# A change to a kernel

A Trainium2 kernel in Tile. Each change is traced through the code before it is run; then its result is given, and at the end why.

## The inputs

From the reference program:

~~~python
D_MODEL = 1024
BATCH = 1
SEQ = 1024
DEPTH = 1
GRID_W = 64
CTX_LEN = 256
LRU_WIDTH = 1280
LRU_BLOCKS = 16
LRU_BLOCK = LRU_WIDTH // LRU_BLOCKS
LRU_CONV = 4
LRU_C = 8.0
RWKV_HEAD = 64
RWKV_WIDTH = 1024
RWKV_HEADS = RWKV_WIDTH // RWKV_HEAD
LORA_W = 64
LORA_A = 64
LORA_G = 160
RWKV_IN = 3 * RWKV_WIDTH + 2 * LORA_W + 2 * LORA_A + LORA_G
N_IN = 2 * LRU_WIDTH + RWKV_IN + 2 * D_MODEL
D_FF = ((8 * D_MODEL // 3 + 255) // 256) * 256
RMS_EPS = 1e-6
GN_EPS = 64e-5
L2_EPS = 1e-12
kernel_name = 'hybrid_rglru_rwkv7_prefix_block'
~~~

The reference program's inputs, by name, type and shape:

~~~text
x: float32 [1, 1024, 1024]
c: float32 [1, 1024]
ctx: float32 [1, 256, 1024]
c_ctx: float32 [1024]
norm_mix_g: float32 [1, 1024]
norm_ffn_g: float32 [1, 1024]
w_mod: float32 [1, 1024, 6144]
b_mod: float32 [1, 6144]
w_in: float32 [1, 1024, 8096]
lru_conv_w: float32 [1, 2, 4, 1280]
lru_conv_b: float32 [1, 2, 1280]
lru_wa: float32 [1, 2, 16, 80, 80]
lru_ba: float32 [1, 2, 1280]
lru_wx: float32 [1, 2, 16, 80, 80]
lru_bx: float32 [1, 2, 1280]
lru_lambda: float32 [1, 2, 1280]
w_o_lru: float32 [1, 1280, 1024]
rwkv_mu: float32 [1, 2, 3488]
rwkv_w0: float32 [1, 2, 1024]
rwkv_w2: float32 [1, 2, 64, 1024]
rwkv_a0: float32 [1, 2, 1024]
rwkv_a2: float32 [1, 2, 64, 1024]
rwkv_g2: float32 [1, 160, 1024]
rwkv_k_k: float32 [1, 1024]
rwkv_k_a: float32 [1, 1024]
rwkv_r_k: float32 [1, 16, 64]
rwkv_ln_g: float32 [1, 1024]
rwkv_ln_b: float32 [1, 1024]
w_o_rwkv: float32 [1, 1024, 1024]
w_out: float32 [1, 1024, 1024]
w_ffn_in: float32 [1, 1024, 5632]
w_ffn_out: float32 [1, 2816, 1024]
norm_final_g: float32 [1024]
~~~

## The kernel

This version passes the check below. Parts that the changes do not touch are left out, as marked.

~~~python
import math
from contextlib import ExitStack
import concourse.bass as bass
import concourse.tile as tile
from concourse import mybir
from concourse._compat import with_exitstack
F32 = mybir.dt.float32
F32R = mybir.dt.float32r
AF = mybir.ActivationFunctionType
ALU = mybir.AluOpType
AX = mybir.AxisListType
PSUM = bass.MemoryType.PSUM
DRAM = bass.MemoryType.DRAM
P = 128
D = 1024
KD = D // P
SEQ = 1024
CTX = 256
T = SEQ + CTX
GRID_W = 64
ROWS = SEQ // GRID_W
LRU = 1280
LBLK = 16
LB = 80
NH = 16
DFF = 2816
KF = DFF // P
LORA_G2 = 32
C0 = math.exp(-0.5)
NEGC0 = -C0
RMS_EPS = 1e-6
GN_EPS = 64e-5
L2_EPS = 1e-12
SEGS = ((0, 512), (512, 512), (1024, 256))
UX0, UY0, R0, K0, V0, WD0, AD0, GD0, GL0, GR0 = 0, 10, 20, 28, 36, 44, 45, 46, 47, 55
class Ctx:
    pass
def bcast(ap, axis, n):
    a = ap.unsqueeze(axis)
    shape = list(a.shape)
    shape[axis] = n
    return a.to_broadcast(shape)
def split(nc, hi, lo, src, eng=None):
    if eng is None:
        nc.scalar.copy(hi, src)
    else:
        eng.tensor_copy(hi, src)
    nc.vector.tensor_tensor(lo, src, hi.bitcast(F32), ALU.subtract)
def load_split(k, src, n, tag):
    nc = k.nc
    raw = k.wpool.tile([P, n], F32, name="wraw_" + tag, tag="wraw", bufs=k.wbufs[0])
    nc.sync.dma_start(raw, src)
    hi = k.wpool.tile([P, n], F32R, name="whi_" + tag, tag="whi", bufs=k.wbufs[1])
    lo = k.wpool.tile([P, n], F32R, name="wlo_" + tag, tag="wlo", bufs=k.wbufs[1])
    split(nc, hi, lo, raw)
    return hi, lo
def mm3(nc, out, wh, wl, xh, xl, first, last):
    nc.tensor.matmul(out, wh, xh, start=first, stop=False)
    nc.tensor.matmul(out, wh, xl, start=False, stop=False)
    nc.tensor.matmul(out, wl, xh, start=False, stop=last)
def rstd_all(k, pool, psum, src, n, tag, bufs=2):
    nc = k.nc
    sq = pool.tile([P, KD, n], F32, name="sq_" + tag, tag="sq", bufs=bufs)
    nc.scalar.activation(sq, src, AF.Square)
    ss = psum.tile([P, 512], F32, name="ss_" + tag, tag="ss", bufs=2)
    for kk in range(KD):
        nc.tensor.matmul(ss[:, 0:n], k.ones, sq[:, kk], start=(kk == 0), stop=(kk == KD - 1))
    rt = pool.tile([P, n], F32, name="rt_" + tag, tag="rt", bufs=2)
    nc.scalar.activation(rt, ss[:, 0:n], AF.Sqrt, bias=k.eps_rms, scale=1.0 / D)
    rs = pool.tile([P, n], F32, name="rs_" + tag, tag="rstd", bufs=5)
    nc.vector.reciprocal(rs, rt)
    return rs
def modulated(k, pool, src, rs, n, gs, sh, hi, lo, tag):
    nc = k.nc
    for kk in range(KD):
        t = pool.tile([P, n], F32, name=f"mt_{tag}_{kk}", tag="mt", bufs=4)
        nc.vector.scalar_tensor_tensor(t, src[:, kk], gs[:, kk:kk + 1], rs, ALU.mult, ALU.mult)
        nc.scalar.activation(hi[:, kk], t, AF.Identity, bias=sh[:, kk:kk + 1])
        nc.vector.scalar_tensor_tensor(lo[:, kk], t, sh[:, kk:kk + 1], hi[:, kk].bitcast(F32), ALU.add, ALU.subtract)
def adaln_pe(k, pool, psum, t, cs):
    nc = k.nc
    wm = pool.tile([P, 2, D], F32, name=f"wm{t}", tag="wm", bufs=2)
    nc.sync.dma_start(wm, k.A["w_mod"][t:t + 2].rearrange("t p f -> p t f"))
    ps = psum.tile([P, 2, 2], F32, name=f"psmod{t}", tag="psmod", bufs=2)
    for i in range(2):
        for kk in range(KD):
            nc.tensor.matmul(ps[:, i], wm[:, i, kk * P:(kk + 1) * P], k.csil[:, kk], start=(kk == 0), stop=(kk == KD - 1))
    nc.vector.tensor_tensor(k.modv[:, t:t + 2], ps, bcast(k.bmod[:, t:t + 2], 2, 2), ALU.add)
def adaln_dve(k, pool, csb, t, cs):
    nc = k.nc
    wm = pool.tile([P, 2, D], F32, name=f"wmt{t}", tag="wmt", bufs=2)
    nc.sync.dma_start(wm, k.A["w_modT"][t - 8:t - 6].rearrange("t p f -> p t f"))
    for i in range(2):
        for c in cs:
            scr = pool.tile([P, D], F32, name=f"scr{t}_{i}_{c}", tag="scr", bufs=1)
            nc.vector.scalar_tensor_tensor(scr, wm[:, i], 1.0, csb[:, c], ALU.mult, ALU.mult, accum_out=k.modv[:, t + i, c:c + 1])
    for c in cs:
        nc.vector.tensor_tensor(k.modv[:, t:t + 2, c], k.modv[:, t:t + 2, c], k.bmod[:, t:t + 2], ALU.add)
def silu_rows(k, pool):
    csb = pool.tile([P, 2, D], F32, name="csb")
    k.nc.sync.dma_start(csb, bcast(k.A["c_rows"], 0, P))
    k.nc.scalar.activation(csb, csb, AF.Silu)
    return csb
def small(k, name, shape, pool=None):
    t = (pool or k.cpool).tile(shape, F32, name="c_" + name)
    k.nc.sync.dma_start(t, k.A[name])
    return t
def phase0(k):
# ... lines 109 to 115 left out
    k.ones = k.cpool.tile([P, P], F32, name="ones")
    nc.gpsimd.memset(k.ones, 1.0)
    k.eps_rms = k.cpool.tile([P, 1], F32, name="eps_rms")
    nc.gpsimd.memset(k.eps_rms, RMS_EPS)
    k.csil = k.cpool.tile([P, KD, 2], F32, name="csil")
    nc.scalar.activation(k.csil, cc, AF.Silu)
    k.modv = k.cpool.tile([P, 48, 2], F32, name="modv")
def phase0_h(k):
    nc, A = k.nc, k.A
    with k.tc.tile_pool(name="p0", bufs=1) as pool, k.tc.tile_pool(name="ps0", bufs=1, space=PSUM) as ps:
        csb = silu_rows(k, pool)
        xs, rs = [], []
        for s in range(5):
            xt = pool.tile([P, KD, 256], F32, name=f"xt{s}")
            nc.sync.dma_start(xt, A["ctxT"] if s == 4 else A["xT"][:, :, s * 256:(s + 1) * 256])
            xs.append(xt)
            if s < 4:
                adaln_pe(k, pool, ps, 2 * s, (0, 1))
                adaln_dve(k, pool, csb, 8 + 2 * s, (0, 1))
        for s in range(5):
            rs.append(rstd_all(k, pool, ps, xs[s], 256, f"x{s}", 1))
        gs = k.cpool.tile([P, 2, KD], F32, name="gs_mix")
        sh = k.cpool.tile([P, 2, KD], F32, name="sh_mix")
# ... lines 139 to 144 left out
def inproj(k, m, ps, has_ctx, mt=P, src=None):
    nc = k.nc
    src = k.A["w_in"][m] if src is None else src
    outs = [(ps.tile([P, 512], F32, name=f"pin{m}_{c}", tag="in", bufs=4)[0:mt, 0:w], c, w) for c, w in SEGS[0:3 if has_ctx else 2]]
    for f in range(2):
        n = KD // 2 * mt
        raw = k.wpool.tile([P, n], F32, name=f"wraw{m}_{f}", tag="wraw", bufs=2)
        nc.sync.dma_start(raw, src[:, f * n:(f + 1) * n])
        hi = k.wpool.tile([P, n], F32R, name=f"whi{m}_{f}", tag="whi", bufs=3)
        lo = k.wpool.tile([P, n], F32R, name=f"wlo{m}_{f}", tag="wlo", bufs=3)
        split(nc, hi, lo, raw)
        for o, c, w in outs:
            for kk in range(4):
                kg = f * 4 + kk
                mm3(nc, o, hi[:, kk * mt:(kk + 1) * mt], lo[:, kk * mt:(kk + 1) * mt],
                    k.hhi[:, kg, c:c + w], k.hlo[:, kg, c:c + w], kg == 0, kg == KD - 1)
    return outs
def phase_ux(k):
    nc = k.nc
    with k.tc.tile_pool(name="pux", bufs=2) as pool, k.tc.tile_pool(name="psux", bufs=2, space=PSUM) as ps, \
            k.tc.tile_pool(name="pl1", bufs=1) as k.lpool1, k.tc.tile_pool(name="plru", bufs=2) as lp:
        lru_consts(k)
        bg = lru_blocks(k, lp, ps)
        done = 0
        for m in range(10):
            outs = inproj(k, UX0 + m, ps, True)
            u = pool.tile([P, T], F32, name=f"ux{m}", tag="ux")
            ul = u[:, 0:SEQ].rearrange("p (r c) -> p r c", c=GRID_W)
            for q in range(2):
                nc.scalar.copy(ul[:, :, 32 * q:32 * q + 32], outs[q][0].rearrange("p (c r) -> p r c", r=ROWS))
            nc.scalar.copy(u[:, SEQ:T], outs[2][0])
            nc.sync.dma_start(k.ux_d[m * P:(m + 1) * P, :], u)
            while done < 13 * (m * P // LB):
                next(bg, None)
                done += 1
        for m in range(10):
            u = pool.tile([P, SEQ], F32, name=f"uy{m}", tag="ux")
            for o, c, w in inproj(k, UY0 + m, ps, False):
                nc.scalar.copy(u[:, c:c + w], o)
            nc.sync.dma_start(k.uy_d[m * P:(m + 1) * P, :], u)
            while done < 13 * 14 + 26 * (m + 1) // 10:
                next(bg, None)
                done += 1
        for _ in bg:
            pass
def lru_consts(k):
    nc = k.nc
    n = [LB, LBLK, 2]
    k.lcw = small(k, "lru_conv_w", [LB, LBLK, 2, 4], k.lpool1)
    k.lcb = small(k, "lru_conv_b", n, k.lpool1)
    k.lba = small(k, "lru_ba", n, k.lpool1)
    k.lbx = small(k, "lru_bx", n, k.lpool1)
    lam = small(k, "lru_lambda", n, k.lpool1)
    w = [k.lpool1.tile(n, F32, name=f"lt{i}") for i in range(5)]
    ab, e, s, s2, p = w
    nc.scalar.activation(ab, lam, AF.Abs)
    nc.scalar.activation(e, ab, AF.Exp, scale=-1.0)
    nc.vector.tensor_scalar(s, e, 2.0, None, ALU.add)
    nc.vector.reciprocal(s2, s)
    nc.vector.tensor_tensor(s, e, s2, ALU.mult)
    nc.vector.tensor_tensor(s2, s, s, ALU.mult)
    nc.vector.memset(p, 1.0 / 17.0)
    for j in range(7, -1, -1):
        nc.vector.tensor_tensor(p, p, s2, ALU.mult)
        nc.vector.tensor_scalar(p, p, 1.0 / (2 * j + 1), None, ALU.add)
    nc.vector.tensor_tensor(p, p, s, ALU.mult)
    nc.vector.tensor_scalar(ab, lam, -1.0, 0.0, ALU.mult, ALU.max)
    k.cpos = k.lpool1.tile(n, F32, name="cpos")
    nc.vector.scalar_tensor_tensor(k.cpos, p, 2.0, ab, ALU.mult, ALU.add)
    nc.vector.tensor_scalar(k.cpos, k.cpos, 8.0, None, ALU.mult)
    k.cneg = k.lpool1.tile(n, F32, name="cneg")
    nc.vector.tensor_scalar(k.cneg, k.cpos, -1.0, None, ALU.mult)
UPAD = 3 + CTX + 3 + SEQ + 3
UQ = CTX + 3 + SEQ
def lru_blocks(k, pool, ps):
    nc = k.nc
    ups = [k.lpool1.tile([LB, UPAD], F32, name=f"upad{i}") for i in range(2)]
    for u in ups:
        nc.gpsimd.memset(u[:, 0:3], 0.0)
        nc.gpsimd.memset(u[:, 3 + CTX:6 + CTX], 0.0)
        nc.gpsimd.memset(u[:, UPAD - 3:UPAD], 0.0)
    def load(n):
        up = ups[n % 2]
        rows = slice(n * LB, (n + 1) * LB)
        nc.sync.dma_start(up[:, 3:3 + CTX], k.ux_d[rows, SEQ:T])
        nc.sync.dma_start(up[:, 6 + CTX:6 + CTX + SEQ], k.ux_d[rows, 0:SEQ])
        gw = pool.tile([LB, 2, 2, LB], F32, name=f"gw{n}", tag="gw")
        nc.sync.dma_start(gw, k.A["lru_w"][n])
        return up, gw
    nxt = load(0)
    for n in range(LBLK):
        up, gw = nxt
        rows = slice(n * LB, (n + 1) * LB)
        st = lambda nm, d: pool.tile([LB, UQ], F32, name=f"{nm}{n}_{d}", tag=nm)
        sc = lambda v, d: v[:, n, d:d + 1]
        xcs, gts, as_, ss = [], [], [], []
        for d in range(2):
            xc = st("lxc", d)
            tap = lambda j: up[:, j:j + UQ] if d == 0 else up[:, 6 - j:6 - j + UQ]
            nc.scalar.activation(xc, tap(3), AF.Identity, bias=sc(k.lcb, d), scale=k.lcw[:, n, d, 3:4])
            for j in range(3):
                nc.vector.scalar_tensor_tensor(xc, tap(j), k.lcw[:, n, d, j:j + 1], xc, ALU.mult, ALU.add)
            xcs.append(xc)
            yield
        if n + 1 < LBLK:
            nxt = load(n + 1)
        for d in range(2):
            gt = []
            for g in range(2):
                pg = ps.tile([LB, 1536], F32, name=f"pg{n}_{d}_{g}", tag="pg", bufs=1)
                for o in range(0, UQ, 512):
                    w = min(512, UQ - o)
                    nc.tensor.matmul(pg[:, o:o + w], gw[:, g, d], xcs[d][:, o:o + w], start=True, stop=True)
                t = st("lg%d" % g, d)
                nc.scalar.activation(t, pg[:, 0:UQ], AF.Sigmoid, bias=sc(k.lba if g == 0 else k.lbx, d))
                gt.append(t)
                yield
            gts.append(gt)
        for d in range(2):
            r, gi = gts[d]
            a = st("la", d)
            nc.scalar.activation(a, r, AF.Exp, scale=sc(k.cneg, d))
            nc.scalar.activation(r, r, AF.Tanh, scale=sc(k.cpos, d))
            nc.vector.tensor_tensor(gi, gi, xcs[d], ALU.mult)
            s = xcs[d]
            nc.scalar.activation(s, a, AF.Square)
            nc.vector.scalar_tensor_tensor(s, s, 1.0, r, ALU.add, ALU.mult)
            as_.append(a)
            yield
        hs = []
        for d in range(2):
            s, a, h = xcs[d], as_[d], gts[d][0]
            nc.scalar.activation(s, s, AF.Sqrt)
            nc.vector.tensor_tensor(s, s, gts[d][1], ALU.mult)
            yield
            c0, l0 = slice(0, CTX), slice(CTX + 3, UQ)
            if d == 0:
                nc.vector.tensor_tensor_scan(h[:, c0], a[:, c0], s[:, c0], 0.0, ALU.mult, ALU.add)
                nc.vector.tensor_tensor_scan(h[:, l0], a[:, l0], s[:, l0], h[:, CTX - 1:CTX], ALU.mult, ALU.add)
            else:
                rv = lambda v, q: v[:, q][:, ::-1]
                nc.vector.tensor_tensor_scan(rv(h, c0), rv(a, c0), rv(s, c0), 0.0, ALU.mult, ALU.add)
                nc.vector.tensor_tensor_scan(rv(h, l0), rv(a, l0), rv(s, l0), h[:, 0:1], ALU.mult, ALU.add)
            hs.append(h)
            yield
        ho = gts[0][1]
        v = lambda h: h[:, CTX + 3:UQ].rearrange("p (r c) -> p r c", c=GRID_W)
        nc.vector.tensor_tensor(ho[:, 0:SEQ].rearrange("p (c r) -> p r c", r=ROWS), v(hs[0]), v(hs[1]), ALU.add)
        nc.sync.dma_start(k.lru_d[rows, :], ho[:, 0:SEQ])
        yield
def shift(k, pool, outs, m, mt, tag, bufs=1):
    nc = k.nc
    n = T if len(outs) == 3 else SEQ
    z = pool.tile([mt, n], F32, name=f"z{m}", tag=tag, bufs=bufs)
    mu = k.mu[:, m] if m < 27 else k.mu2
    cm = k.cmu[:, m:m + 1] if m < 27 else k.cmu2
    for p, o, w in outs:
        nc.scalar.activation(z[:, o:o + w], p, AF.Identity, scale=cm[0:mt])
    for p, o, w in outs:
        r = min(w, SEQ - 1) if o == 0 else w - 1
        l = 0 if o == 512 else 1
        for x, y, c in ((slice(o + 1, o + 1 + r), slice(0, r), 0), (slice(o + l - 1, o + w - 1), slice(l, w), 1)):
            nc.vector.scalar_tensor_tensor(z[:, x], p[:, y], mu[0:mt, c:c + 1], z[:, x], ALU.mult, ALU.add)
    return z
def a2_consts(k):
# ... lines 310 to 312 left out
    for n, mu, sh in (("cmu", k.mu, [P, 27]), ("cmu2", k.mu2, [LORA_G2, 1])):
        c = k.c2pool.tile(sh, F32, name=n)
# ... lines 315 to 322 left out
    k.ka1 = k.c2pool.tile([P, KD], F32, name="ka1")
# ... lines 324 to 326 left out
def kk_norm(k, pool, ps, zk, j):
    nc = k.nc
    sq = pool.tile([P, T], F32, name=f"ksq{j}", tag="ksq", bufs=1)
    nc.scalar.activation(sq, zk, AF.Square, scale=k.kk_k[:, j:j + 1])
    ss = ps.tile([P, 10, 2], F32, name=f"kss{j}", tag="aux")
    for t in range(10):
        nc.tensor.matmul(ss[:, t], sq[:, t * P:(t + 1) * P], k.blk2, start=True, stop=True)
    rt = pool.tile([P, 10, 2], F32, name=f"krt{j}", tag="krt", bufs=1)
    nc.scalar.activation(rt, ss, AF.Sqrt)
    nc.vector.tensor_scalar(rt, rt, L2_EPS, None, ALU.max)
    rr = pool.tile([P, 10, 2], F32, name=f"krr{j}", tag="krr", bufs=1)
    nc.vector.reciprocal(rr, rt)
    rx = pool.tile([P, 10, 2, 64], F32, name=f"krx{j}", tag="ksq", bufs=1)
    nc.scalar.copy(rx, bcast(rr, 3, 64))
    kk = pool.tile([P, T], F32, name=f"kk{j}", tag="kk", bufs=1)
    for o, n in SEGS:
        pb = ps.tile([P, 512], F32, name=f"kpb{j}_{o}", tag="aux")
        for t in range(n // P):
            nc.tensor.transpose(pb[:, t * P:(t + 1) * P], rx[:, o // P + t].rearrange("p a b -> p (a b)"), k.ident)
        nc.vector.scalar_tensor_tensor(kk[:, o:o + n], zk[:, o:o + n], k.kk_k[:, j:j + 1], pb[:, 0:n], ALU.mult, ALU.mult)
    return kk
def v_rows(k, pool, ps, zv, j):
    nc = k.nc
    vt = pool.tile([P, 10, P], F32, name=f"vt{j}", tag="ksq", bufs=1)
    for o, n in SEGS:
        nt = n // P
        pv = ps.tile([P, 4, P], F32, name=f"pv{j}_{o}", tag="aux")
        for t in range(nt):
            nc.tensor.transpose(pv[:, t], zv[:, o + t * P:o + (t + 1) * P], k.ident)
        nc.scalar.copy(vt[:, o // P:o // P + nt], pv[:, 0:nt])
    nc.sync.dma_start(k.v_d.rearrange("(t p) c -> p t c", p=P)[:, :, j * P:(j + 1) * P], vt)
WSEGS = (1024, 0, 256, 512, 768)
def wkv_operands(k, pool, ps, zr, zk, kk, j):
    nc = k.nc
    cs = slice(j * P, (j + 1) * P)
    n = 256
    k.bc = pool.tile([P, 32, 16, 2], F32, name=f"bc{j}", tag="bc", bufs=1)
    for o in WSEGS:
        lat = o < SEQ
        s0 = o // 64
        sl = slice(o, o + n)
        tl = lambda nm, d, b=None: pool.tile([P, n], F32, name=f"{nm}{j}_{o}_{d}", tag=nm, bufs=b)
        Gs, as_ = [], []
        for d in range(2):
            G = k.gpad[d][k.gturn % 2]
            lo_, hi_ = (0, 64) if d == 0 else (1, 65)
            rs = slice(d * 64, d * 64 + 64)
            pz = ps.tile([P, 2, n], F32, name=f"pz{j}_{o}_{d}", tag="aux")
            nc.tensor.matmul(pz[:, 0], k.w2[rs, cs], k.wdT[rs, sl], start=True, stop=True)
            nc.tensor.matmul(pz[:, 1], k.a2[rs, cs], k.adT[rs, sl], start=True, stop=True)
            nc.scalar.activation(G[:, :, lo_:hi_], pz[:, 0].rearrange("p (a b) -> p a b", b=64), AF.Sigmoid, bias=k.w0[:, d, j:j + 1])
            a = tl("av", d)
            nc.scalar.activation(a, pz[:, 1], AF.Sigmoid, bias=k.a0[:, d, j:j + 1])
            f = G.rearrange("p a b -> p (a b)")
            if d == 0:
                nc.vector.tensor_tensor_scan(f[:, ::-1], k.reset[:, 1:261][:, ::-1], f[:, ::-1], 0.0, ALU.mult, ALU.add)
            else:
                nc.vector.tensor_tensor_scan(f, k.reset[:, 0:260], f, 0.0, ALU.mult, ALU.add)
            Gs.append(G)
            as_.append(a)
        k.gturn += 1
        kds, kms = [], []
        for d in range(2):
            G, a = Gs[d], as_[d]
            ex, inc = (slice(1, 65), slice(0, 64)) if d == 0 else (slice(0, 64), slice(1, 65))
            ep = tl("ep", d)
            nc.scalar.activation(ep.rearrange("p (a b) -> p a b", b=64), G[:, :, ex], AF.Exp, scale=NEGC0)
            em = pool.tile([P, 4, 65], F32, name=f"em{j}_{o}_{d}", tag="em")
            nc.scalar.activation(em, G, AF.Exp, scale=C0)
            nc.scalar.activation(k.pdec[:, d, s0:s0 + 4, j], G[:, :, 0 if d == 0 else 64], AF.Exp, scale=NEGC0)
            kd = tl("kd%d" % d, d, 1)
            nc.vector.tensor_scalar(kd, a, k.ka[:, j:j + 1], k.ka1[:, j:j + 1], ALU.mult, ALU.add)
            nc.vector.tensor_tensor(kd, kd, zk[:, sl], ALU.mult)
            kds.append(kd)
            kb = pool.tile([P, 4, 2, 2, 32], F32, name=f"kb{j}_{o}_{d}", tag="kb")
            kr = pool.tile([P, 4, 2, 2, 32], F32, name=f"kr{j}_{o}_{d}", tag="kr")
            c16 = lambda t: t.rearrange("p (a b) -> p a b", b=32)
            o16 = lambda t, x: t[:, :, :, x].rearrange("p e c s -> p (e c) s")
            nc.vector.tensor_tensor(o16(kb, 0), c16(kd), c16(ep), ALU.mult)
            nc.vector.scalar_tensor_tensor(a, kk[:, sl], -1.0, a, ALU.mult, ALU.mult)
            nc.vector.tensor_tensor(o16(kb, 1), c16(a), c16(ep), ALU.mult)
            s3 = lambda t: t.rearrange("p (e c s) -> p e c s", c=2, s=32)
            e3 = lambda w: em[:, :, w].rearrange("p e (c s) -> p e c s", s=32)
            nc.vector.tensor_tensor(kr[:, :, :, 1], s3(kk[:, sl]), e3(inc), ALU.mult)
            if lat:
                nc.vector.tensor_tensor(kr[:, :, :, 0], s3(zr[:, sl]), e3(ex), ALU.mult)
            else:
                nc.gpsimd.memset(o16(kr, 0), 0.0)
            for h in range(2):
                nc.sync.dma_start(k.kr_d[d, s0:s0 + 4, :, 2 * j + h].rearrange("e p f -> p e f"),
                                  kr[64 * h:64 * h + 64].rearrange("p e c x s -> p e (c x s)"))
            km = pool.tile([P, 4, 2, P], F32, name=f"km{j}_{o}_{d}", tag="km")
            pt = ps.tile([P, 4, P], F32, name=f"pkt{j}_{o}_{d}", tag="aux")
            for e in range(4):
                nc.tensor.transpose(pt[:, e], kb[:, e].rearrange("p c x s -> p (c x s)"), k.ident)
            nc.scalar.copy(km[:, :, :, 0:64], pt.rearrange("p e (h i) -> p e h i", h=2))
            kms.append((km, kb, kr))
        pm = ps.tile([P, 2, 2, 4, 64], F32, name=f"pm{j}_{o}", tag="pm", bufs=1)
        fl = lambda t, h, e, c: t[64 * h:64 * h + 64, e, c].rearrange("p x s -> p (x s)")
        for d, (km, kb, kr) in enumerate(kms):
            for c in range(2):
                for e in range(4):
                    for h in range(2):
                        nc.tensor.matmul(pm[64 * c:64 * c + 64, h, d, e], fl(kb, h, e, c), fl(kr, h, e, c), start=True, stop=True)
            for c in range(2):
                g = slice(64 * d + 32 * c, 64 * d + 32 * c + 32)
                dst = k.bc[g, :, s0:s0 + 4] if lat else k.bcc[g, :, j % 4]
                nc.scalar.copy(dst.rearrange("s t e h -> s h e t"), pm[64 * c + 32:64 * c + 64, :, d, :, 32:64])
            nc.vector.tensor_tensor(km[:, :, :, 64:P].rearrange("p e h t -> p h e t"), pm[:, :, d], bcast(bcast(k.msk[:, d], 1, 4), 1, 2), ALU.mult)
            nc.sync.dma_start(k.kbm_d[d, s0:s0 + 4, :, 2 * j:2 * j + 2].rearrange("e p h f -> p e (h f)"), km.rearrange("p e h f -> p e (h f)"))
        if lat:
            nc.vector.tensor_tensor(kds[0], kds[0], kds[1], ALU.add)
            nc.vector.tensor_tensor(kds[0], kds[0], zr[:, sl], ALU.mult)
            pbn = ps.tile([P, 2, 2], F32, name=f"pbn{j}_{o}", tag="aux")
            for t in range(2):
                nc.tensor.matmul(pbn[:, t], kds[0][:, t * P:(t + 1) * P], k.rkblk[:, j], start=True, stop=True)
            nc.vector.tensor_copy(k.bonus[:, o // P:o // P + 2, j], pbn)
        yield
def wkv_inverse(k, pool, bc, j, ctx):
    nc = k.nc
    nm = f"{j}_{int(ctx)}"
    X = pool.tile([P, 32, 32], F32, name="X" + nm, tag="X", bufs=1)
    nc.gpsimd.memset(X, 0.0)
    nc.gpsimd.memset(X.rearrange("p a b -> p (a b)")[:, ::33], 1.0)
    bpt = pool.tile([P, 32, 32], F32, name="bp" + nm, tag="bp", bufs=1)
    nc.vector.transpose(bpt[0:64], bc[0:64])
    nc.vector.transpose(bpt[64:P, :, ::-1], bc[64:P, ::-1, :])
    yield
    for t in range(31):
        m = 31 - t
        tmp = pool.tile([P, 256], F32, name=f"it{nm}_{t}", tag="itmp", bufs=2)
# ... lines 458 to 460 left out
        if t % 8 == 7:
            yield
    xo = pool.tile([P, 32, 32], F32, name="xo" + nm, tag="bp", bufs=1)
    xv = xo.rearrange("p v t -> p t v")
    nc.vector.transpose(xv[0:64], X[0:64])
    nc.vector.transpose(xv[64:P, ::-1, :], X[64:P, :, ::-1])
    for g in range(4):
# ... lines 468 to 474 left out
        else:
            nc.sync.dma_start(k.x_d[d, :, 0:16, c, 2 * j:2 * j + 2].rearrange("p e h t -> p e (h t)"), src.rearrange("p (e h) t -> p e (h t)", h=2))
    yield
def phase_a2(k):
    nc = k.nc
    with k.tc.tile_pool(name="pa2c", bufs=1) as cp, k.tc.tile_pool(name="pa2", bufs=2) as pool, \
            k.tc.tile_pool(name="psa2", bufs=2, space=PSUM) as ps:
        k.c2pool = cp
        a2_consts(k)
        k.pdec = cp.tile([P, 2, 20, KD], F32, name="pdec")
        k.reset = cp.tile([P, 261], F32, name="reset")
        nc.gpsimd.memset(k.reset, 1.0)
        nc.gpsimd.memset(k.reset[:, ::65], 0.0)
        k.gpad, k.gturn = [], 0
        for d in range(2):
            g = [cp.tile([P, 4, 65], F32, name=f"gpad{d}_{i}") for i in range(2)]
            for t in g:
                nc.gpsimd.memset(t[:, :, (64 if d == 0 else 0):][:, :, 0:1], 0.0)
            k.gpad.append(g)
        k.msk = cp.tile([P, 2, 64], F32, name="msk")
        nc.sync.dma_start(k.msk, k.A["wkv_mask"])
        for n in ("w2", "a2"):
            t = cp.tile([P, D], F32, name="l" + n)
            nc.sync.dma_start(t, k.A["rwkv_" + n])
            setattr(k, n, t)
        k.bcc = cp.tile([P, 32, 4, 4, 2], F32, name="bcc")
        z = shift(k, cp, inproj(k, WD0, ps, True), WD0 - R0, P, "wdT")
        nc.scalar.activation(z, z, AF.Tanh)
        k.wdT = z
        k.adT = shift(k, cp, inproj(k, AD0, ps, True), AD0 - R0, P, "adT")
        for m, mt, src, dst in ((GD0, P, None, k.gd_d[0:P]), (28 + R0 - 1, LORA_G2, k.A["w_gd2"], k.gd_d[P:P + LORA_G2])):
            z = shift(k, pool, inproj(k, m, ps, False, mt, src), m - R0, mt, "zr", 1)
            nc.scalar.activation(z, z, AF.Sigmoid)
            nc.sync.dma_start(dst, z)
        fl = lambda b: b.rearrange("p t a b -> p t (a b)")
        def gates():
            for m, dst, i in [(GL0 + i, k.gl_d, i) for i in range(8)] + [(GR0 + i, k.gr_d, i) for i in range(8)]:
                for po, c, w in inproj(k, m, ps, False):
                    o = pool.tile([P, 512], F32, name=f"ev{m}_{c}", tag="ev")
                    nc.scalar.activation(o, po, AF.Sigmoid)
                    nc.sync.dma_start(dst[i * P:(i + 1) * P, c:c + w], o)
                yield
        gate = gates()
        invs = []
        def turn(n):
            for _ in range(n):
                while invs and next(invs[0], 0) == 0:
                    invs.pop(0)
        for j in range(KD):
            zk = shift(k, pool, inproj(k, K0 + j, ps, True), K0 + j - R0, P, "zk", 1)
            zr = shift(k, pool, inproj(k, R0 + j, ps, False), j, P, "zr", 1)
            kk = kk_norm(k, pool, ps, zk, j)
            for i, _ in enumerate(wkv_operands(k, pool, ps, zr, zk, kk, j)):
                if i in (0, 2):
                    next(gate, None)
                if i == 1:
                    zv = shift(k, pool, inproj(k, V0 + j, ps, True), V0 + j - R0, P, "zv")
                    v_rows(k, pool, ps, zv, j)
                if i == 0 and j % 4 == 3:
                    invs.append(wkv_inverse(k, pool, k.bcc.rearrange("p t a b c -> p t (a b c)"), j, True))
                turn(2)
            turn(100)
            invs.append(wkv_inverse(k, pool, fl(k.bc), j, False))
            turn(1)
        turn(100)
        nc.sync.dma_start(k.pd_d, k.pdec.rearrange("p d e j -> p (d e j)"))
def interleave(main, nmain, bg, nbg):
    done = 0
    for i, _ in enumerate(main):
        while done < nbg * (i + 1) // nmain:
            next(bg, None)
            done += 1
    for _ in bg:
        pass
NU = 2 * NH
NSTEP = 40
NRING = 3
ORDER = ([8, 9] + list(range(8)), [9, 8] + list(range(7, -1, -1)))
def wkv_setup(k):
    nc, bp = k.nc, k.bp
    z = lambda n, sh: bp.tile(sh, F32, name=n)
# ... lines 556 to 559 left out
    for t in k.xbd:
        nc.gpsimd.memset(t, 0.0)
    k.pb = z("pb", [64, 2, 2, 20, KD])
    nc.sync.dma_start(k.pb.rearrange("p h d e j -> p h (d e j)"), k.pd_d.rearrange("(h p) f -> p h f", p=64))
    k.xc = {}
    k.tvu = None
def chunk(s, d):
    return ORDER[d][s // 4], (s % 4 if d == 0 else 3 - s % 4)
def new_tvu(k, s):
    nc = k.nc
    ts = []
    for a in range(2):
        t = k.bpool.tile([P, 2, 8, 64], F32, name=f"tvu{s}_{a}", tag=f"tvu{a}", bufs=3)
        for d in range(2):
            b, c = chunk(s, d)
            r0 = b * P + c * 32
            nc.sync.dma_start(t[64:96, d].rearrange("p h i -> p (h i)"), k.v_d[r0:r0 + 32, a * 512:a * 512 + 512])
        ts.append(t)
    return ts
def wkv_load(k, s):
    nc = k.nc
    sk = k.skx[s % NRING]
    if s % 4 == 0:
        xc = k.bpool.tile([P, 4, 2, 4, 32], F32, name=f"xc{s}", tag="xc", bufs=2)
        for g in range(4):
# ... lines 585 to 587 left out
            for a in range(2):
                nc.sync.dma_start(xc[32 * g:32 * g + 32, :, a].rearrange("p n v t -> p n (v t)"), src[:, :, a])
        k.xc[s // 4] = xc
    for d in range(2):
        b, c = chunk(s, d)
        sc, ci = b * 2 + c // 2, c % 2
        ds = slice(d * NH, (d + 1) * NH)
        nc.sync.dma_start(sk[0:64, ds, 64:P], k.kr_d[d, sc].rearrange("p h (c f) -> p h c f", c=2)[:, :, ci])
        nc.sync.dma_start(sk[64:P, ds].rearrange("p h f -> p (h f)"), k.kbm_d[d, sc, 64 * ci:64 * ci + 64].rearrange("p h f -> p (h f)"))
def wkv_chain(k, s):
    nc, pool, ps = k.nc, k.bpool, k.psb
    lat = s >= 8
    if k.tvu is None:
        k.tvu = new_tvu(k, s)
        for t in k.tvu:
            nc.vector.memset(t[0:64], 0.0)
    tvu = k.tvu
    sk = k.skx[s % NRING]
    nxt = new_tvu(k, s + 1) if s + 1 < NSTEP else None
    xb = k.xbd[s % 2]
    for g in range(4):
        gr = slice(32 * g, 32 * g + 32)
        nc.gpsimd.tensor_copy(xb[gr, :, g], k.xc[s // 4][gr, chunk(s, g // 2)[1]].rearrange("p a v t -> p (a v) t"))
    unit = lambda a, d, i: d * NH + a * 8 + i
    ru, rs = [], []
    for a in range(2):
        t = ps.tile([P, 2, 4, 64], F32, name=f"ru{s}_{a}", tag="ru", bufs=2)
        for g in range(4):
            for v in range(4):
                i = (g % 2) * 4 + v
                nc.tensor.matmul(t[32 * g:32 * g + 32, 0, v], sk[0:96, unit(a, g // 2, i), 96:P], tvu[a][0:96, g // 2, i], start=True, stop=True)
        r = pool.tile([P, 4, 64], F32, name=f"rs{s}_{a}", tag="rs", bufs=2)
        nc.scalar.copy(r, t[:, 0])
        ru.append(t)
        rs.append(r)
    yield
    for a in range(2):
        for v in range(4):
            nc.tensor.matmul(ru[a][:, 1, v], xb[:, a * 4 + v].rearrange("p a b -> p (a b)"), rs[a][:, v], start=True, stop=True)
        for g in range(4):
            gr = slice(32 * g, 32 * g + 32)
            h0 = (g % 2) * 4
            (nc.scalar.copy if g % 2 else nc.vector.tensor_copy)(tvu[a][96:P, g // 2, h0:h0 + 4], ru[a][gr, 1])
    yield
    m = slice(0, 96 if lat else 64)
    ys = [pool.tile([96, D], F32, name=f"ys{s}_{d}", tag=f"ys{d}", bufs=2) for d in range(2)] if lat else None
    for a in range(2):
        for d in range(2):
            b, c = chunk(s, d)
            py = ps.tile([P, 8, 64], F32, name=f"py{s}_{a}_{d}", tag="py", bufs=3)
            for i in range(8):
                nc.tensor.matmul(py[m, i], sk[:, unit(a, d, i), m], tvu[a][:, d, i], start=True, stop=True)
            if nxt is not None:
                nt = nxt[a][0:64, d]
                if s % 2 == 0:
                    nc.scalar.copy(nt, py[0:64])
# ... lines 644 to 647 left out
            if lat:
                nc.scalar.copy(ys[d][64:96, a * 512:a * 512 + 512], py[64:96].rearrange("p v i -> p (v i)"))
                if a:
                    nc.sync.dma_start(k.y_d[d, b * P + c * 32:b * P + c * 32 + 32], ys[d][64:96])
        yield
    k.tvu = nxt
def phase_b(k):
    with k.tc.tile_pool(name="bp", bufs=1) as k.bp, k.tc.tile_pool(name="bpool", bufs=1) as k.bpool, \
            k.tc.tile_pool(name="psb", bufs=1, space=PSUM) as k.psb:
# ... lines 657 to 667 left out
def group_norm(k, pool, ps, tb):
    nc = k.nc
    tok = slice(tb * P, (tb + 1) * P)
    big = lambda nm: pool.tile([P, NH, 64], F32, name=f"{nm}{tb}", tag=nm)
    sm = lambda nm: pool.tile([P, NH], F32, name=f"{nm}{tb}", tag=nm)
    flat = lambda t: t.rearrange("p a i -> p (a i)")
    y, y1, v = big("gy"), big("gy1"), big("gv")
    for t, src in ((y, k.y_d[0, tok]), (y1, k.y_d[1, tok]), (v, k.v_d[tok])):
# ... lines 676 to 678 left out
    nc.vector.tensor_reduce(s, y, AX.X, ALU.add)
    nc.vector.tensor_scalar(s, s, 1.0 / 64, None, ALU.mult)
    nc.vector.tensor_tensor(y, y, bcast(s, 2, 64), ALU.subtract)
    nc.scalar.activation(y1, y, AF.Square)
    nc.vector.tensor_reduce(s2, y1, AX.X, ALU.add)
    nc.scalar.activation(rt, s2, AF.Sqrt, bias=k.eps_gn, scale=1.0 / 64)
# ... lines 685 to 690 left out
    pg = ps.tile([P, D], F32, name=f"pgate{tb}", tag="pgate", bufs=1)
# ... lines 692 to 696 left out
    pt = ps.tile([P, KD, P], F32, name=f"prw{tb}", tag="prw", bufs=1)
# ... lines 698 to 700 left out
def proj(k, ps, name, w, nk, xs):
    nc = k.nc
    p = ps.tile([P, 512], F32, name=name, tag="mm")
    for kk in range(nk):
        c = slice(kk * P, (kk + 1) * P)
        mm3(nc, p, w[0][:, c], w[1][:, c], xs[0](kk), xs[1](kk), kk == 0, kk == nk - 1)
    return p
def phase_c1(k):
    nc, A, tc = k.nc, k.A, k.tc
    with tc.tile_pool(name="pc1", bufs=1) as cp, tc.tile_pool(name="psc1", bufs=3, space=PSUM) as ps:
        t1 = cp.tile([P, KD, SEQ], F32, name="t1")
        k.rwT = k.x1
        with tc.tile_pool(name="pc1a", bufs=1) as gp, tc.tile_pool(name="pc1l", bufs=2) as lp:
            for n, src, sh in (("gd1", k.gd_d[0:P], [P, SEQ]), ("gd2", k.gd_d[P:P + LORA_G2], [LORA_G2, SEQ]),
                               ("g21", A["rwkv_g2"][0:P], [P, D]), ("g22", A["rwkv_g2"][P:P + LORA_G2], [LORA_G2, D]),
                               ("lng", A["rwkv_ln_g"], [P, D]), ("lnb", A["rwkv_ln_b"], [P, D])):
                t = gp.tile(sh, F32, name="n_" + n)
                nc.sync.dma_start(t, src)
                setattr(k, n, t)
            def gn():
                for tb in range(8):
                    group_norm(k, gp, ps, tb)
                    yield
            def lru_side():
                for q in range(2):
                    sl = slice(q * 512, q * 512 + 512)
                    hs, ls = [], []
                    for i in range(10):
                        r = slice(i * P, (i + 1) * P)
                        h = lp.tile([P, 512], F32, name=f"lh{q}_{i}", tag="lh")
                        u = lp.tile([P, 512], F32, name=f"lu{q}_{i}", tag="lu")
# ... lines 732 to 735 left out
                        hi = lp.tile([P, 512], F32R, name=f"lhi{q}_{i}", tag="lhi", bufs=10)
                        lo = lp.tile([P, 512], F32R, name=f"llo{q}_{i}", tag="llo", bufs=10)
# ... lines 738 to 740 left out
                    for o in range(KD):
                        w = load_split(k, A["w_o_lru"][o], 10 * P, f"ol{q}_{o}")
                        g = lp.tile([P, 512], F32, name=f"gl{q}_{o}", tag="lu")
# ... lines 744 to 748 left out
        with tc.tile_pool(name="pc1b", bufs=1) as bp, tc.tile_pool(name="pc1g", bufs=2) as lp:
            rhi = bp.tile([P, KD, SEQ], F32R, name="rhi")
            rlo = bp.tile([P, KD, SEQ], F32R, name="rlo")
# ... lines 752 to 755 left out
            for o in range(KD):
                w = load_split(k, A["w_o_rwkv"][o], D, f"or{o}")
                g = lp.tile([P, SEQ], F32, name=f"gr{o}", tag="g")
# ... lines 759 to 764 left out
        with tc.tile_pool(name="pc1m", bufs=1) as bp:
            mhi = bp.tile([P, KD, SEQ], F32R, name="mhi")
            mlo = bp.tile([P, KD, SEQ], F32R, name="mlo")
# ... lines 768 to 775 left out
FGROUPS = ((0, 6), (6, 6), (12, 5), (17, 5))
def phase_c2(k):
    nc, A, tc = k.nc, k.A, k.tc
    with tc.tile_pool(name="pc2", bufs=1) as cp:
        hhi = cp.tile([P, KD, SEQ], F32R, name="fhi")
        hlo = cp.tile([P, KD, SEQ], F32R, name="flo")
        gs = cp.tile([P, KD], F32, name="gs_ffn")
        nc.vector.tensor_scalar(gs, k.modv[:, 32:40, 0], 1.0, None, ALU.add)
        nc.vector.tensor_tensor(gs, gs, k.gffn, ALU.mult)
        sh = cp.tile([P, KD], F32, name="sh_ffn")
        nc.vector.tensor_copy(sh, k.modv[:, 24:32, 0])
        with tc.tile_pool(name="pc2n", bufs=2) as pool, tc.tile_pool(name="psc2n", bufs=2, space=PSUM) as ps:
# ... lines 788 to 791 left out
        with tc.tile_pool(name="pc2f", bufs=2) as pool, tc.tile_pool(name="psc2", bufs=2, space=PSUM) as ps:
            for f0, nf in FGROUPS:
                ahi = pool.tile([P, 6, SEQ], F32R, name=f"ahi{f0}", tag="ahi", bufs=1)
                alo = pool.tile([P, 6, SEQ], F32R, name=f"alo{f0}", tag="alo", bufs=1)
                for i in range(nf):
# ... lines 797 to 799 left out
                    for q in range(2):
# ... lines 801 to 804 left out
                        a = pool.tile([P, 512], F32, name=f"sil{f}_{q}", tag="sil")
# ... lines 806 to 814 left out
def phase_out(k):
    nc, tc = k.nc, k.tc
    with tc.tile_pool(name="pout", bufs=2) as pool, tc.tile_pool(name="psout", bufs=2, space=PSUM) as ps:
        for s in range(4):
            sl = slice(s * 256, s * 256 + 256)
            rs = rstd_all(k, pool, ps, k.x1[:, :, sl], 256, f"o{s}")
            xn = pool.tile([P, KD, 256], F32, name=f"xo{s}", tag="xn")
            for kk in range(KD):
                nc.vector.scalar_tensor_tensor(xn[:, kk], k.x1[:, kk, sl], k.gfin[:, kk:kk + 1], rs, ALU.mult, ALU.mult)
            nc.sync.dma_start(k.out.rearrange("(k p) t -> p k t", p=P)[:, :, sl], xn)
def scratch(k):
    d = k.dpool
    t = lambda n, s: d.tile(s, F32, name=n)
    k.ux_d = t("ux_d", [LRU, T])
    k.lru_d = t("lru_d", [LRU, SEQ])
# ... lines 830 to 840 left out
def tile_hybrid_block(ctx: ExitStack, tc: tile.TileContext, A, out, stop=None, dump=None):
    k = Ctx()
    k.tc, k.nc, k.A, k.out = tc, tc.nc, A, out
    pool = lambda *a, **b: ctx.enter_context(tc.tile_pool(*a, **b))
# ... lines 845 to 847 left out
    def end(name, **arrs):
        if dump is not None and stop == name:
            for n, a in arrs.items():
                k.nc.sync.dma_start(dump[n], a)
        return stop == name
    phase0(k)
    with ExitStack() as ha:
        hp = ha.enter_context(tc.tile_pool(name="hpool", bufs=1))
        k.hhi = hp.tile([P, KD, T], F32R, name="hhi")
        k.hlo = hp.tile([P, KD, T], F32R, name="hlo")
        k.wpool = ha.enter_context(tc.tile_pool(name="wpool", bufs=2))
# ... lines 859 to 864 left out
        k.bonus = k.cpool.tile([P, 8, 8, 2], F32, name="bonus")
# ... lines 866 to 874 left out
    k.x1 = xp.tile([P, KD, SEQ], F32, name="x1")
    k.eps_gn = k.cpool.tile([P, 1], F32, name="eps_gn")
# ... lines 877 to 882 left out
def unlayout(r):
    import numpy as np
    return np.ascontiguousarray(np.asarray(r).T.reshape(GRID_W, ROWS, D).transpose(1, 0, 2).reshape(1, SEQ, D))
# ... lines 886 to 890 left out
    def ktiles(a):
        return ca(a.reshape(-1, P, a.shape[1]).transpose(1, 0, 2))
    def wtiles(w):
        kin, n = w.shape
        return ca(w.reshape(kin // P, P, n // P, P).transpose(2, 1, 0, 3).reshape(n // P, P, kin))
    def cols(v):
        return ca(v.reshape(-1, P).T)
# ... lines 898 to 950 left out
_INS = ['x', 'c', 'ctx', 'c_ctx', 'norm_mix_g', 'norm_ffn_g', 'w_mod', 'b_mod', 'w_in', 'lru_conv_w', 'lru_conv_b',
# ... lines 952 to 954 left out
def kernel(**inputs):
# ... lines 956 to 962 left out
    for name, a in layout({n: inputs[n] for n in _INS}).items():
        a = _np.ascontiguousarray(a)
        arrays[f"in_{name}_dram"] = a
        args[name] = nc.dram_tensor(f"in_{name}_dram", a.shape, _mybir.dt.from_np(a.dtype), kind="ExternalInput").ap()
    out = nc.dram_tensor("out_0_dram", (D, SEQ), F32, kind="ExternalOutput").ap()
# ... lines 968 to 972 left out
~~~

## The check

Each version is built for the chip and then run in the instruction-level simulator with its race detector on. The run must end, and the outputs must be finite and agree with the reference within bounds. A version can fail by a data race, a semaphore race, a deadlock, NaN or inf, wrong values, a read of memory that it has not written, or a refusal by the build. The simulator fills memory that was never written with NaN and refuses most reads of bytes that still belong to an earlier tile. Tile gives a tile its slot at its first write; tiles of one tag take their slots in the order in which the code first writes them, while other ready work may be reordered; a deadlock over slots is found when the kernel is built.

## Change 1, to the kernel above

~~~diff
--- before.py
+++ after.py
@@ -33,6 +33,7 @@
 L2_EPS = 1e-12
 SEGS = ((0, 512), (512, 512), (1024, 256))
 UX0, UY0, R0, K0, V0, WD0, AD0, GD0, GL0, GR0 = 0, 10, 20, 28, 36, 44, 45, 46, 47, 55
+NOSYNC = mybir.DependencyInfo(mybir.DependencyClass.NoSync, mybir.DependencyReason.DATA)
 class Ctx:
     pass
 def bcast(ap, axis, n):
@@ -161,8 +162,8 @@
     return outs
 def phase_ux(k):
     nc = k.nc
-    with k.tc.tile_pool(name="pux", bufs=2) as pool, k.tc.tile_pool(name="psux", bufs=2, space=PSUM) as ps, \
-            k.tc.tile_pool(name="pl1", bufs=1) as k.lpool1, k.tc.tile_pool(name="plru", bufs=2) as lp:
+    with k.tc.tile_pool(name="pux", bufs=1) as pool, k.tc.tile_pool(name="psux", bufs=2, space=PSUM) as ps, \
+            k.tc.tile_pool(name="pl1", bufs=1) as k.lpool1, k.tc.tile_pool(name="plru", bufs=4) as lp:
         lru_consts(k)
         bg = lru_blocks(k, lp, ps)
         done = 0
@@ -174,7 +175,7 @@
                 nc.scalar.copy(ul[:, :, 32 * q:32 * q + 32], outs[q][0].rearrange("p (c r) -> p r c", r=ROWS))
             nc.scalar.copy(u[:, SEQ:T], outs[2][0])
             nc.sync.dma_start(k.ux_d[m * P:(m + 1) * P, :], u)
-            while done < 13 * (m * P // LB):
+            while done < 12 * (m * P // LB):
                 next(bg, None)
                 done += 1
         for m in range(10):
@@ -182,7 +183,7 @@
             for o, c, w in inproj(k, UY0 + m, ps, False):
                 nc.scalar.copy(u[:, c:c + w], o)
             nc.sync.dma_start(k.uy_d[m * P:(m + 1) * P, :], u)
-            while done < 13 * 14 + 26 * (m + 1) // 10:
+            while done < 12 * 14 + 24 * (m + 1) // 8:
                 next(bg, None)
                 done += 1
         for _ in bg:
@@ -228,70 +229,74 @@
         rows = slice(n * LB, (n + 1) * LB)
         nc.sync.dma_start(up[:, 3:3 + CTX], k.ux_d[rows, SEQ:T])
         nc.sync.dma_start(up[:, 6 + CTX:6 + CTX + SEQ], k.ux_d[rows, 0:SEQ])
-        gw = pool.tile([LB, 2, 2, LB], F32, name=f"gw{n}", tag="gw")
+        gw = pool.tile([LB, 2, 2, LB], F32, name=f"gw{n}", tag="gw", bufs=2)
         nc.sync.dma_start(gw, k.A["lru_w"][n])
         return up, gw
+    def act(*a, **b):
+        ins = nc.scalar.activation(*a, **b).ins
+        if k.act_last is not None:
+            k.tc.add_manual_dep(ins, k.act_last, NOSYNC, reason="table order")
+        k.act_last = ins.name
+    k.act_last = None
     nxt = load(0)
-    for n in range(LBLK):
-        up, gw = nxt
-        rows = slice(n * LB, (n + 1) * LB)
-        st = lambda nm, d: pool.tile([LB, UQ], F32, name=f"{nm}{n}_{d}", tag=nm)
-        sc = lambda v, d: v[:, n, d:d + 1]
-        xcs, gts, as_, ss = [], [], [], []
-        for d in range(2):
-            xc = st("lxc", d)
-            tap = lambda j: up[:, j:j + UQ] if d == 0 else up[:, 6 - j:6 - j + UQ]
-            nc.scalar.activation(xc, tap(3), AF.Identity, bias=sc(k.lcb, d), scale=k.lcw[:, n, d, 3:4])
-            for j in range(3):
-                nc.vector.scalar_tensor_tensor(xc, tap(j), k.lcw[:, n, d, j:j + 1], xc, ALU.mult, ALU.add)
-            xcs.append(xc)
+    prev = None
+    for n in range(LBLK + 1):
+        cur = None
+        if n < LBLK:
+            up, gw = nxt
+            st = lambda nm, d: pool.tile([LB, UQ], F32, name=f"{nm}{n}_{d}", tag=nm)
+            sc = lambda v, d: v[:, n, d:d + 1]
+            cur = []
+            for d in range(2):
+                xc = st("lxc", d)
+                tap = lambda j: up[:, j:j + UQ] if d == 0 else up[:, 6 - j:6 - j + UQ]
+                act(xc, tap(3), AF.Identity, bias=sc(k.lcb, d), scale=k.lcw[:, n, d, 3:4])
+                for j in range(3):
+                    nc.vector.scalar_tensor_tensor(xc, tap(j), k.lcw[:, n, d, j:j + 1], xc, ALU.mult, ALU.add)
+                cur.append([xc, st("lg0", d), st("lg1", d), st("la", d)])
+                yield
+            if n + 1 < LBLK:
+                nxt = load(n + 1)
+            for d in range(2):
+                for g in range(2):
+                    t = cur[d][1 + g]
+                    for o, w in ((0, 1024), (1024, UQ - 1024)):
+                        pg = ps.tile([LB, 1024], F32, name=f"pg{n}_{d}_{g}_{o}", tag="pg", bufs=2)
+                        for q in range(0, w, 512):
+                            e = min(512, w - q)
+                            nc.tensor.matmul(pg[:, q:q + e], gw[:, g, d], cur[d][0][:, o + q:o + q + e], start=True, stop=True)
+                        act(t[:, o:o + w], pg[:, 0:w], AF.Sigmoid, bias=sc(k.lba if g == 0 else k.lbx, d))
+                    yield
+            for d in range(2):
+                xc, r, gi, a = cur[d]
+                act(a, r, AF.Exp, scale=sc(k.cneg, d))
+                act(r, r, AF.Tanh, scale=sc(k.cpos, d))
+                nc.gpsimd.tensor_tensor(gi, gi, xc, ALU.mult)
+                nc.gpsimd.tensor_tensor(xc, a, a, ALU.mult)
+                nc.vector.scalar_tensor_tensor(xc, xc, 1.0, r, ALU.add, ALU.mult)
+                yield
+        if prev is not None:
+            for d in range(2):
+                act(prev[d][0], prev[d][0], AF.Sqrt)
             yield
-        if n + 1 < LBLK:
-            nxt = load(n + 1)
-        for d in range(2):
-            gt = []
-            for g in range(2):
-                pg = ps.tile([LB, 1536], F32, name=f"pg{n}_{d}_{g}", tag="pg", bufs=1)
-                for o in range(0, UQ, 512):
-                    w = min(512, UQ - o)
-                    nc.tensor.matmul(pg[:, o:o + w], gw[:, g, d], xcs[d][:, o:o + w], start=True, stop=True)
-                t = st("lg%d" % g, d)
-                nc.scalar.activation(t, pg[:, 0:UQ], AF.Sigmoid, bias=sc(k.lba if g == 0 else k.lbx, d))
-                gt.append(t)
+            for d in range(2):
+                s, h, gi, a = prev[d]
+                nc.vector.tensor_tensor(s, s, gi, ALU.mult)
+                c0, l0 = slice(0, CTX), slice(CTX + 3, UQ)
+                if d == 0:
+                    nc.vector.tensor_tensor_scan(h[:, c0], a[:, c0], s[:, c0], 0.0, ALU.mult, ALU.add)
+                    nc.vector.tensor_tensor_scan(h[:, l0], a[:, l0], s[:, l0], h[:, CTX - 1:CTX], ALU.mult, ALU.add)
+                else:
+                    rv = lambda v, q: v[:, q][:, ::-1]
+                    nc.vector.tensor_tensor_scan(rv(h, c0), rv(a, c0), rv(s, c0), 0.0, ALU.mult, ALU.add)
+                    nc.vector.tensor_tensor_scan(rv(h, l0), rv(a, l0), rv(s, l0), h[:, 0:1], ALU.mult, ALU.add)
                 yield
-            gts.append(gt)
-        for d in range(2):
-            r, gi = gts[d]
-            a = st("la", d)
-            nc.scalar.activation(a, r, AF.Exp, scale=sc(k.cneg, d))
-            nc.scalar.activation(r, r, AF.Tanh, scale=sc(k.cpos, d))
-            nc.vector.tensor_tensor(gi, gi, xcs[d], ALU.mult)
-            s = xcs[d]
-            nc.scalar.activation(s, a, AF.Square)
-            nc.vector.scalar_tensor_tensor(s, s, 1.0, r, ALU.add, ALU.mult)
-            as_.append(a)
+            ho = prev[0][2]
+            v = lambda h: h[:, CTX + 3:UQ].rearrange("p (r c) -> p r c", c=GRID_W)
+            nc.vector.tensor_tensor(ho[:, 0:SEQ].rearrange("p (c r) -> p r c", r=ROWS), v(prev[0][1]), v(prev[1][1]), ALU.add)
+            nc.sync.dma_start(k.lru_d[(n - 1) * LB:n * LB, :], ho[:, 0:SEQ])
             yield
-        hs = []
-        for d in range(2):
-            s, a, h = xcs[d], as_[d], gts[d][0]
-            nc.scalar.activation(s, s, AF.Sqrt)
-            nc.vector.tensor_tensor(s, s, gts[d][1], ALU.mult)
-            yield
-            c0, l0 = slice(0, CTX), slice(CTX + 3, UQ)
-            if d == 0:
-                nc.vector.tensor_tensor_scan(h[:, c0], a[:, c0], s[:, c0], 0.0, ALU.mult, ALU.add)
-                nc.vector.tensor_tensor_scan(h[:, l0], a[:, l0], s[:, l0], h[:, CTX - 1:CTX], ALU.mult, ALU.add)
-            else:
-                rv = lambda v, q: v[:, q][:, ::-1]
-                nc.vector.tensor_tensor_scan(rv(h, c0), rv(a, c0), rv(s, c0), 0.0, ALU.mult, ALU.add)
-                nc.vector.tensor_tensor_scan(rv(h, l0), rv(a, l0), rv(s, l0), h[:, 0:1], ALU.mult, ALU.add)
-            hs.append(h)
-            yield
-        ho = gts[0][1]
-        v = lambda h: h[:, CTX + 3:UQ].rearrange("p (r c) -> p r c", c=GRID_W)
-        nc.vector.tensor_tensor(ho[:, 0:SEQ].rearrange("p (c r) -> p r c", r=ROWS), v(hs[0]), v(hs[1]), ALU.add)
-        nc.sync.dma_start(k.lru_d[rows, :], ho[:, 0:SEQ])
-        yield
+        prev = cur
 def shift(k, pool, outs, m, mt, tag, bufs=1):
     nc = k.nc
     n = T if len(outs) == 3 else SEQ
~~~

### Trace

1. Hunks in order.
- `NOSYNC`: new constant for manual order edges.
- `phase_ux` pools: `pux` bufs 2→1 (tag `ux`), `plru` bufs 2→4 (tags `lxc`, `lg0`, `lg1`, `la`).
- Pacing of `bg`: 13→12 steps per block in the ux loop; `12 * 14 + 24 * (m + 1) // 8` in the uy loop.
- `gw` pinned at `bufs=2`.
- `act()` chains the LRU activations on ScalarE with NoSync edges.
- Block loop becomes a pipeline: front half for block n, back half (`prev`) for block n-1.
- PSUM tag `pg`: `[LB, 1536]` bufs 1 → `[LB, 1024]` bufs 2.
- Two multiplies move to `nc.gpsimd`; the Square activation becomes `a * a`.

2. PSUM space in pool `psux`. Which tags live there? `inproj(k, UX0 + m, ps, True)` allocates `ps.tile([P, 512], F32, ..., tag="in", bufs=4)`. Each tile is 2048 B, one bank, so 4 banks. Old `pg`: 1536 × 4 = 6144 B = 3 banks × 1, total 7. New `pg`: 1024 × 4 = 4096 B = 2 banks × 2 = 4, total 8. The Trainium skill, "PSUM — Partial Sum Buffer", gives 8 banks of 2 KiB per partition: 8192 + 8192 = 16384 B, exactly the limit. `ps0` closes with the `with` of `phase0_h`. The outer pools of `tile_hybrid_block` are partly left out; the printed ones are not PSUM, and `psa2` under the same outer scope takes `in` 4 + `aux` 2 + `pm` 2 (2·2·4·64·4 = 4096 B) = 8 banks in the passing code, so no outer bank is held there. It fits.

3. SBUF space. UQ = 256 + 3 + 1024 = 1283, so 5132 B per tile per partition, padded slightly. Old `plru`: four tags × 2 × 5132 = 41056 B plus `gw` 2 × 1280. New: 4 × 4 × 5132 = 82112 B plus 2560. Growth is 41056 B, less 5120 B for the dropped `ux` slot. Live set per partition:
- `hhi`, `hlo`: 2 × 8 × 1280 × 4 = 81920.
- `wpool`: n = 512, 2048 B × (2 + 3 + 3) = 16384.
- `pux`: 5120.
- `ups`: UPAD = 1289, 2 × 5156 = 10312.
- LRU constants: 512 + eleven tiles of 128 B, about 2 KiB.
- `plru`: 84672.
The sum is about 200500 B. The Trainium skill, "SBUF — State Buffer", gives about 208 KiB (212992 B) usable, which leaves about 12 KiB. Printed `cpool` tiles: `ones` 512, `modv` 384, `bonus` 512, `csil` 64, `gs`, `sh`, an identity of about 512, roughly 2.1 KiB. The remaining constants are in lines left out. `x1` is allocated after the `ha` stack. The printed lines leave room.

4. Pacing against `ux_d` writes. Does `load(n)` get traced before its rows are written? Yields per iteration: n = 0 has 2 + 4 + 2 = 8; n = 1..15 have 8 + 1 + 2 + 1 = 12; n = 16 has 4. The total is 8 + 180 + 4 = 192 = 12 × 16. Iteration n ≥ 1 starts after 12n − 4 yields. `load(n + 1)` runs after two more yields, in call 12n − 1; `load(0)` runs in call 1 and `load(1)` in call 3. After tile m the calls reach 12q with q = 128m // 80, so the highest block loaded is q + 1, needing rows below 80(q + 2). Rows written: 128(m + 1).
- m = 0: q = 0, no call.
- m = 1: q = 1, needs 240, has 256.
- m = 2: q = 3, needs 400, has 384.

5. At m = 2 the bound is 12 × 3 = 36 calls. Iteration 3 starts after 8 + 12 + 12 = 32 yields. Calls 33 and 34 do the two convolutions, and call 35 runs `nxt = load(n + 1)` with n = 3. That is `load(4)`, with `rows = slice(320, 400)`, reading `k.ux_d[rows, SEQ:T]` and `k.ux_d[rows, 0:SEQ]`. At this point only `k.ux_d[0:384]` has been traced as written (m = 0, 1, 2). Rows 384..399 are written by m = 3, traced later. The passing code differed: 13 yields per block (2 + 4 + 2 + 4 + 1), so 13q calls end exactly at block q − 1's last yield. The highest load there is q, needing 80(q + 1) = 320 ≤ 384. The short first iteration, 8 yields against 12, puts the new generator four calls ahead and past the next `load`.

6. What does Tile make of it? The read is traced before the write, so no read-after-write edge exists for rows 384..399. The later `nc.sync.dma_start(k.ux_d[m * P:(m + 1) * P, :], u)` gets a write-after-read edge on that load instead. The order is therefore fixed the wrong way, with no race: the load reads 16 DRAM rows that nothing has written. Other trips:
- m = 3: q = 4, needs 480, has 512.
- m = 4: q = 6, needs 640, has 640.
- m = 5: q = 8, needs 800, has 768: short again.
- m = 7: q = 11, needs 1040, has 1024: short.
- m = 9: q = 14, needs 1280, has 1280.

7. How does it surface? `ux_d` is `d.tile(s, F32, name=n)` in a DRAM pool, first in `scratch`. The bytes belong to no earlier tile in the printed lines, so they hold the NaN fill. The NaN lands in partitions 64..79 of `up`, passes into `xc`, and the gate matmul contracts over all 80 partitions, so every channel of block 4 turns NaN. It flows through the scans into `lru_d` and on to the output.

8. Slots. Tags `lxc`, `lg0`, `lg1`, `la` take two tiles per block; `cur` and `prev` live together make four, equal to bufs 4. Block n + 1's first write needs block n − 1's slots, whose last readers (back half of iteration n, including the `ho` DMA) are traced earlier. `gw` n + 1 needs the slot of `gw` n − 1, whose matmuls are done. `pg` alternates two slots, each freed by its Sigmoid. `ux` with one slot waits for the previous store only. The `act` edges follow trace order. No cycle appears in these lines.

9. Operands and values. The `pg` matmul pieces are 0:512, 512:1024 and, for o = 1024, 0:259; each stays in one bank with `start=True`. The GpSimd multiplies use SBUF tiles only. `gi * xc` precedes the overwrite `xc = a * a` on the same partitions. `prev` unpacks as s = `xc`, h = `r`, `gi`, `a`, matching the old roles, and `lru_d[(n - 1) * LB:n * LB]` is the row range of block n − 1. Whether `add_manual_dep(ins, k.act_last, ...)` is accepted as written is builder behaviour that is not printed; the argument form matches an instruction, a name and a dependency.

10. Weighing. Space fits on the printed lines and no deadlock is found. The fault certain on every schedule is `load(4)` at call 35, reading unwritten rows 384..399 of `ux_d`, repeated at m = 5 and m = 7. Since never-written memory is NaN-filled and the bytes are not another tile's, the forecast is NaN in block 4 and then the output. A direct report of the unwritten read is the second possibility, and an SBUF refusal a distant third.

Verdict before the run: it produces NaN or inf (chance of passing: 3 in 100).

### Result

The version produced NaN or inf.

~~~text
NonfiniteError: ux_d_60 has 4096 nan elements, 20%
~~~

## Trying a fix

Step 5 found it. The message counts the first DMA of `load(4)`: rows 320..399 by 256 context columns are 20480 elements, and the unwritten rows 384..399 hold 16 × 256 = 4096, 20%. The bound must subtract the four calls that iteration 0 lacks; step 6's later trips share it.

~~~diff
--- before.py
+++ after.py
@@ -176,5 +176,5 @@
             nc.scalar.copy(u[:, SEQ:T], outs[2][0])
             nc.sync.dma_start(k.ux_d[m * P:(m + 1) * P, :], u)
-            while done < 12 * (m * P // LB):
+            while done < 12 * (m * P // LB) - 4:
                 next(bg, None)
                 done += 1
~~~

After 12q - 4 calls iteration q - 1 is complete and the highest load is q, needing 80(q + 1) rows. With 80q <= 128m this is at most 128m + 80, below 128(m + 1), for every m. The uy loop starts from 164 calls with all of `ux_d` written. No space total changes. The remaining risk is a fault in later blocks or in the back half, hidden so far. Chance of passing: 89 in 100.

The patched version passed the check.

The pass confirms that stopping four calls earlier lets every `ux_d` load follow its stores in trace order, and no second fault showed. The patched version was not run on a chip. The patch cures the fault and keeps the pipeline, the slots and the GpSimd multiplies. It gives up four calls of head start on the ux trips, which pass to the uy loop; its bound needed no mending. The try said that the bound must subtract four, which is stricter than the rule: `load(q + 1)` is traced in call 12q - 1, so subtracting two would already stop before it. Subtracting four stops at a block's end, as the old code did.

## Why change 1 failed

The deciding rule is that `load(n)` must be traced after the stores of all `ux_d` rows below 80(n + 1), because Tile draws its dependencies in trace order. It comes from the code's `load` and pacing loop. Before the change, 13 calls per 13-yield block protected these lines: they stopped at a block's end.

A chip would be harmed too (not run): nothing makes the load wait for the later store, so it takes whatever those DRAM rows held.

The trace in hindsight. Step 5 decided it, on the yield count of step 4, and the repaired bound passed. The message names `ux_d` itself, so the run likely stopped at the load; the spread of NaN to the output in steps 7 and 10 was not run.

Steps 2 and 3 rested partly on left-out pools and constants, and step 9 left `add_manual_dep` open. The build accepted all three, since the version reached the simulator, and the patched version ran to the end with them. The shortfalls at m = 5 and m = 7 in step 6 are the same fault; the patched version does not have them.

To carry over. When a generator paced by a count of `next()` calls is turned into a pipeline, recount its yields per iteration, the short first one included. For every trip of the driving loop, check that the furthest prefetch reads only DRAM rows whose stores are already traced.
